# A change to a kernel

A Trainium2 kernel in raw Bass. Each change is traced through the code before it is run; then its result is given, and at the end why.

## The inputs

From the reference program:

~~~python
D_MODEL = 2048
BATCH = 1
SEQ = 256
DEPTH = 1
CHUNK = 64
N_META = 16
Q_BLOCK = 128
EPS = 1e-6
D_SSM = D_MODEL // 2
SSM_GROUP = 16
N_SSM_GROUPS = D_SSM // SSM_GROUP
SSM_STATE = 64
DT_MIN = 1e-3
DT_MAX = 1e-1
MLA_HEADS = 8
QK_NOPE = 128
QK_ROPE = 64
V_HEAD = 128
Q_LORA = 512
KV_LORA = 256
D_ATTN = MLA_HEADS * V_HEAD
ROPE_BASE = 10000.0
D_MIX = D_SSM + D_ATTN
D_IN = D_SSM + Q_LORA + KV_LORA + QK_ROPE
D_FF = 5504
CONV_W = 3
_first_inputs = first_inputs
_narrow_inputs = first_inputs
DEPTH_2 = 2
HEAD_DIM = 128
N_MIXERS = 4
HEADS_PER_MIXER = D_MODEL // HEAD_DIM // N_MIXERS
GROUP_WIDTH = HEADS_PER_MIXER * HEAD_DIM
MIX_WIDTH = N_MIXERS * GROUP_WIDTH
ROPE_THETA = 500000.0
ROPE_FRACTION = 4
NSA_KV_WIDTH = HEAD_DIM
NSA_CMP_BLOCK = 32
NSA_CMP_STRIDE = 16
NSA_CMP_HIDDEN = 256
NSA_SLC_BLOCK = 64
NSA_TOPK = 16
NSA_LOCAL_BLOCKS = 2
NSA_WINDOW = 512
DIFF_QK_DIM = HEAD_DIM // 2
D_FF_2 = 5632
CONV_WIDTH = 3
NEG_INF = -1e30
FORCE_SCORE = 1e9
def setup_inputs(seed=0):
    out = dict(first_inputs(seed))
    for name, value in second_inputs(seed + 1).items():
        if name != "x":
            out[name + "_2"] = value
    return out
def setup_inputs(seed=0):
    import zlib
    import numpy as np
    out = dict(_drawn_inputs(seed))
    spreads = {}
    factors = {'lam_re': 3.229,
     'norm_mix_pre_2': 8.0,
     'norm_mix_post_2': 8.0,
     'norm_mlp_pre_2': 8.0,
     'norm_mlp_post_2': 8.0,
     'nsa_pe_k_2': 8.0,
     'nsa_pe_v_2': 8.0,
     'nsa_cmp_k1_2': 8.0,
     'nsa_cmp_k2_2': 8.0,
     'nsa_cmp_v1_2': 8.0,
     'nsa_cmp_v2_2': 7.11,
     'fox_forget_bias_2': 8.0,
     'diff_lambda_2': 8.0,
     'diff_norm_2': 64.0,
     'mlp_conv_b_2': 28.234}
    for name, (base, spread) in spreads.items():
        noise = np.random.default_rng([zlib.crc32(name.encode()), seed]).standard_normal(out[name].shape)
        drawn = base * np.exp(spread * noise) if base else spread * noise
        out[name] = jnp.asarray(drawn.astype(out[name].dtype))
    for name, factor in factors.items():
        out[name] = (out[name] * factor).astype(out[name].dtype)
    return out
~~~

## The kernel

This version passes the check below. Parts that the changes do not touch are left out, as marked.

~~~python
import math
from contextlib import ExitStack
import concourse.bass as bass
import numpy as np
from concourse import mybir
F32 = mybir.dt.float32
F32R = mybir.dt.float32r
ALU = mybir.AluOpType
ACT = mybir.ActivationFunctionType
P = 128
D = 2048
DC = D // P
# ... lines 13 to 17 left out
T1 = META + SEQ
# ... lines 19 to 23 left out
QT1 = ((0, 80), (80, 128), (208, 64))
PAIRS = 32
J1 = T1 // 4
ANGLES = (1, 2, 3, 4, 8, 16, 32, 64, 128, 256)
SPANS = [(2 ** j, min(2 ** j, J1 - 2 ** j)) for j in range(7)]
S0 = 4
LATE = (2, 6, 10)
KEYS1 = (80, 208, 272)
# ... lines 32 to 41 left out
TOKW = 272
# ... lines 43 to 47 left out
        at = [slots + h for h in range(halves)]
# ... lines 49 to 84 left out
    at = 0
# ... lines 86 to 104 left out
TK = T1 - META + 2
# ... lines 106 to 112 left out
    at = 0
# ... lines 114 to 173 left out
    def at(self, name, shape, offset, dtype=F32):
        self.serial += 1
        return self.nc.alloc_sbuf_tensor_at(f"{name}_{self.serial}", shape, dtype, offset=self.base + offset)
R_RAW = 0
R_WHI = R_RAW + RAW * TILE * 4
R_X = R_WHI + RAW * TILE * 4
CH = T1 * 4
R_XN = R_X + 16 * CH
R_F = R_XN + 32 * CH
R_Y = R_F + 32 * CH
R_C = R_Y + 16 * CH
R_C_SIZE = NC2 * 4 + 64
R_V = R_C + (R_C_SIZE + 31) // 32 * 32
R_S = R_V + (max(NV1, NV2) * 4 + 31) // 32 * 32
R_END = 212864
def build(nc, ins, outs, dbg=None, upto=None):
    ctx = ExitStack()
    with ctx:
        b = Builder(nc, ctx)
        assert R_S + 24000 < R_END, (R_S, R_END)
        sem = lambda n: ctx.enter_context(nc.semaphore(n))
# ... lines 195 to 206 left out
        A = [ctx.enter_context(nc.psum_tensor(f"att{s}", [P, 512], F32)) for s in range(4)]
        stream = ins["stream"]
        class Phase:
# ... lines 210 to 216 left out
            def sem(self, name):
                s = nc.alloc_semaphore(f"{self.name}_{name}")
                self.sems.append(s)
                return s
# ... lines 221 to 231 left out
        xT = b.at("xT", [P, DC, T1], R_X)
# ... lines 233 to 236 left out
        u1 = b.at("u", [P, 16, T1], R_Y)
        cur = {"c": c1, "map": C1}
        def cst(name, n):
            return cur["c"][:, cur["map"][name]:cur["map"][name] + n]
# ... lines 241 to 247 stand in the diff
        kvl = b.at("kv_lo", [P, 2, T1], R_XN + 10 * CH, F32R)
        qn = b.at("q_nope", [P, 8, T1], R_XN + 12 * CH)
        qp = b.at("q_pe", [P, 4, T1], R_XN + 20 * CH)
        kn = b.at("k_nope", [P, 8, T1], R_XN + 24 * CH)
        by_cos_ = b.at("rope_a", [P, 2, T1], R_XN)
        by_sin_ = b.at("rope_b", [P, 2, T1], R_XN + 2 * CH)
# ... lines 254 to 260 stand in the diff
        tc_ = b.at("c_products", [P, 2, 4, 4, 16], R_S + 2048)
        lat = b.at("latent", [P, 7, T1], R_S + 4096)
        kr = b.at("k_rope", [P, T1], R_S + 12288)
        R_W = R_S + 12288 + CH
        rotated = b.at("rotated", [P, 2, 4, J1], R_W)
        scanned = b.at("scanned", [P, 2, 4, J1], R_W + 2 * CH)
        dec = b.at("decay", [P, 4, J1], R_W + 4 * CH)
        xs = b.at("states", [P, 2, 2, 4, J1 + 1], R_W + 5 * CH)
        R_W2 = R_W + 5 * CH + 64 * (J1 + 1)
        rstd0 = b.at("rstd_in", [P, T1], R_W2)
        rstd_q = b.at("rstd_qa", [P, T1], R_W2 + CH)
        sql = b.at("sq_latent", [P, 2, T1], R_W2 + 2 * CH)
# ... lines 273 to 280 stand in the diff
        tz = b.at("taps", [P, 2, 4, P], R_F + 16384)
        ub = [b.at("u_block", [P, BLK], at) for at in (R_F + 20480, R_W2 + 4 * CH)]
        vt = b.at("u_steps", [P, 8, 4, 16], R_F + 20480 + CH)
        vp = b.at("y_steps", [P, 4, P], R_F + 22528 + CH)
        braw = b.at("b_raw", [P, 2, PAIRS, 16], R_F + 24576 + CH)
# ... lines 286 to 297 left out
        NA = len(ANGLES)
        s5raw = b.at("s5_raw", [P, 96], R_Q)
        sm = b.at("s5_small", [P, 8, PAIRS], R_Q + 384)
        pt_ = b.at("power_tmp", [P, 4, PAIRS, 3], R_Q + 384 + 1024)
# ... lines 302 to 308 stand in the diff
        def rotations(eng, h, tmp, part, level, first=0, last=len(SPANS)):
            cos, sin = (tab[:, a, 16 * h:16 * h + 16, :] for a in range(2))
            if first == 0:
                eng.memset(cos[:, :, 0:1], 1.0)
                eng.memset(sin[:, :, 0:1], 0.0).then_inc(level, 1)
            for j in range(first, last):
                k, w = SPANS[j]
                eng.wait_ge(level, j + 1)
                eng.tensor_tensor(cos[:, :, k:k + w], cos[:, :, 0:w], turn(0, j, h, w), ALU.mult)
                eng.tensor_tensor(tmp[:, 0, :, 0:w], sin[:, :, 0:w], turn(1, j, h, w), ALU.mult)
                eng.tensor_tensor(sin[:, :, k:k + w], cos[:, :, 0:w], turn(1, j, h, w), ALU.mult)
                eng.tensor_tensor(tmp[:, 1, :, 0:w], sin[:, :, 0:w], turn(0, j, h, w), ALU.mult).then_inc(part, 1)
                eng.wait_ge(part, j + 1)
                eng.tensor_tensor(cos[:, :, k:k + w], cos[:, :, k:k + w], tmp[:, 0, :, 0:w], ALU.subtract)
                eng.tensor_tensor(sin[:, :, k:k + w], sin[:, :, k:k + w], tmp[:, 1, :, 0:w], ALU.add).then_inc(level, 1)
        units = [(h, i) for h in range(HEADS1) for i in range(3)]
        U = len(units)
        with Phase("front") as ph:
            (s5_in, v_in, c_in, c_rest, s5_rest, eps_set, dt_done, decay, mag_done, angles_done, sines, step, powers, early_to,
             early_part, zeroed, late_to, late_part, d_in, x_paired, c_neg, dec_done, c_part, c_done, bparted, x_done) = (ph.sem(k) for k in (
# ... lines 329 to 331 left out
            (x_high, x_low, x_squared, x_summed, rooted, inverted, l_squared, l_added, l_summed, l_high, l_low, made, by_cos,
             swapped, by_sin) = (ph.sem(k) for k in (
                 "x_high", "x_low", "x_squared", "x_summed", "rooted", "inverted", "l_squared", "l_added", "l_summed", "l_high",
                 "l_low", "made", "by_cos", "swapped", "by_sin"))
            (b_part, b_done, e_made, e_kept, b_turned, b_kept, shifted, t_done, v_turned, v_kept, ub_turned, ub_kept, fed, parts,
# ... lines 337 to 344 stand in the diff
            gain = lambda name, c: v1[:, V1[name] + c:V1[name] + c + 1]
            ident = lambda k: cst("ident", 128)[0:k, 0:k]
            pair = lambda c: slice(4 * c, 4 * c + 4)
            half = lambda g: slice(64 * g, 64 * g + 64)
            @ph.block.sync
            def _(sp):
# ... lines 351 to 372 left out
                sp.wait_ge(x_summed, 8)
# ... lines 374 to 380 left out
                sp.dma_start(xT[:, :, :], ins["hT"].rearrange("p (c t) -> p c t", c=DC)).then_inc(reloaded, 16)
                sp.wait_ge(reloaded, 16)
            @ph.block.gpsimd
            def _(pool):
# ... lines 385 to 397 stand in the diff
                    else:
                        pool.wait_ge(mag_done, 4)
# ... lines 400 to 425 left out
                def back(c):
# ... lines 427 to 434 left out
                        pool.wait_ge(read, c - 1)
                    pool.tensor_tensor(xs[:, c % 2, 0, :, 1:J1 + 1], back_[:, 0, :, :], back_[:, 1, :, :], ALU.subtract)
# ... lines 437 to 449 stand in the diff
                            x = lat[:, 0, :] if i == 0 else qp[:, i - 1, :]
                            pool.wait_ge(bank_free, USE0["q_b", 2] + 4)
                            if i >= 2:
                                pool.wait_ge(bank_free, USE0["rope", 0] + i - 1)
                            pool.tensor_tensor(by_cos_[:, i % 2, :], x, cst("cos", T1), ALU.mult).then_inc(by_cos, 1)
# ... lines 455 to 459 left out
            def _(pe):
# ... lines 461 to 464 left out
                def in_step(n, c):
                    at = slice(c * P, c * P + P)
                    return step3(bank(USE0["in", n])[:, 0:T1], whi[:, slot(n), at], wlo[:, slot(n), at], xh[:, c, :], xl[:, c, :],
# ... lines 468 to 474 stand in the diff
                    if c >= 2:
# ... lines 476 to 544 left out
                def side(n):
                    c, odd = divmod(n - S0, 2)
                    if odd:
                        if 0 <= c < 8:
                            turn_v(c)
                        if 0 <= c - 1 < 8:
                            readout(c - 1)
                        if 0 <= c < 8:
                            feed(c)
                    else:
                        if 0 <= c - 2 < 8:
                            turn_y(c - 2)
                        if 0 <= c < 8:
                            taps(c)
                            turn_b(c)
                            shift(c)
                            turn_u(c)
# ... lines 562 to 575 stand in the diff
                    pe.wait_ge(w_lo, n + 1)
                    if USE0["in", n] >= 4:
                        pe.wait_ge(bank_free, USE0["in", n] - 3)
                    for c in range(DC):
                        m = in_step(n, c)
                    m.then_inc(w_used, 1)
                    if n == 14:
# ... lines 583 to 585 left out
                        pe.matmul(bank(use)[:, 0:T1], cst("ones", 128), sql[:, 0, :], start=True, stop=True).then_inc(l_summed, 1)
                    side(n)
                for i in range(3):
# ... lines 589 to 601 left out
                    if i == 0:
# ... lines 603 to 605 left out
                        pe.matmul(bank(use)[:, 0:T1], cst("ones", 128), sql[:, 0, :], start=True, stop=True).then_inc(l_summed, 1)
# ... lines 607 to 646 left out
                def scores(u):
# ... lines 648 to 652 left out
                    if u >= 2:
                        pe.wait_ge(masked, u - 1)
                    pe.matmul(A[u % 2][0:nq, 0:nk], qn[:, h, q0:q0 + nq], kn[:, h, 0:nk], start=True, stop=False, skip_group_check=True)
                    pe.matmul(A[u % 2][0:nq, 0:nk], qp[rows, h // 2, q0:q0 + nq], kr[rows, 0:nk], start=False, stop=True,
                              skip_group_check=True).then_inc(scored, 1)
                def turn_p(u):
                    h, i = units[u]
                    nq = QT1[i][1]
# ... lines 661 to 672 stand in the diff
                    nq = QT1[i][1]
                    pe.wait_ge(copied, u + 1)
                    if u == 0:
                        pe.wait_ge(bank_free, UB)
                    if u >= 2:
                        pe.wait_ge(taken, u - 1)
# ... lines 679 to 681 left out
                    m.then_inc(valued, 1)
# ... lines 683 to 693 left out
            def _(act):
# ... lines 695 to 708 left out
                def keep_t(c):
                    act.wait_ge(shifted, c + 1)
                    if c == 0:
                        act.wait_ge(zeroed, 3)
# ... lines 713 to 738 left out
                def side(n):
                    c, odd = divmod(n - S0, 2)
                    if odd:
                        if 0 <= c < 8:
                            keep_ub(c)
                        if 0 <= c - 1 < 8:
                            keep_vp(c - 1)
                    else:
                        if 0 <= c - 2 < 6:
                            finish(c - 2)
                        if 0 <= c < 8:
                            keep_b(c)
                            keep_t(c)
                            keep_v(c)
# ... lines 753 to 760 left out
                act.wait_ge(v_in, 16)
                for c in range(DC):
# ... lines 763 to 778 stand in the diff
                for n in range(NB):
                    if n >= 1:
                        hi(n + 2)
                    i = n - 8
                    if 1 <= i < 5:
# ... lines 784 to 786 left out
                        act.activation(sql[:, min(i, 2) - 1, :], lat[:, i, :], ACT.Square).then_inc(l_squared, 1)
                    if n == 14:
# ... lines 789 to 793 left out
                        for e in range(2):
                            act.activation(sql[:, e, :], lat[:, 5 + e, :], ACT.Square).then_inc(l_squared, 1)
# ... lines 796 to 802 left out
                def weigh(u):
                    h, i = units[u]
                    nq, nk = QT1[i][1], KEYS1[i]
                    act.wait_ge(maxed, u + 1)
                    if u >= 3:
                        act.wait_ge(p_turned, u - 2)
                    act.activation(Pr[0:nq, u % 3, 0:nk], Sm[0:nq, u % 2, 0:nk], ACT.Exp, bias=st[0:nq, 1, u % 4:u % 4 + 1],
                                   accum_out=st[0:nq, 2, u % 4:u % 4 + 1]).then_inc(expd, 1)
                def copy_turned(u):
                    h, i = units[u]
                    nq = QT1[i][1]
                    act.wait_ge(p_turned, u + 1)
                    if u >= 2:
                        act.wait_ge(valued, u - 1)
# ... lines 817 to 828 left out
            def _(dve):
# ... lines 830 to 834 left out
                def lo(n):
                    wide = TILE if n < NB else PLAN1[n - NB][2]
                    dve.wait_ge(w_hi, n + 1)
                    dve.tensor_tensor(wlo[:, slot(n), 0:wide], raw[:, slot(n), 0:wide], whi[:, slot(n), 0:wide].bitcast(F32),
                                      ALU.subtract).then_inc(w_lo, 1)
# ... lines 840 to 860 left out
                def factors():
                    dve.wait_ge(sines, 1)
                    dve.wait_ge(mag_done, 4)
                    for a in range(2):
                        m = dve.tensor_tensor(pwc[:, a, :, :], mags[:, :, :].rearrange("p k q -> p q k"),
                                              trig[:, a, 0:4, :].rearrange("p k q -> p q k"), ALU.mult)
                    m.then_inc(powers, 1)
                    dve.wait_ge(powers, 1)
                    dve.tensor_tensor(DEN, lr_, lr_, ALU.mult)
                    link(dve.tensor_tensor(T_A, li_, li_, ALU.mult))
                    dve.tensor_scalar(T_B, pwc[:, 0, :, 0], -1.0, None, ALU.add)
                    link(dve.tensor_tensor(DEN, DEN, T_A, ALU.add))
                    link(dve.reciprocal(DEN, DEN))
                    dve.tensor_tensor(FR, T_B, lr_, ALU.mult)
                    link(dve.tensor_tensor(T_A, pwc[:, 1, :, 0], li_, ALU.mult))
                    link(dve.tensor_tensor(FR, FR, T_A, ALU.add))
                    dve.tensor_tensor(FI, pwc[:, 1, :, 0], lr_, ALU.mult)
                    link(dve.tensor_tensor(T_A, T_B, li_, ALU.mult))
                    link(dve.tensor_tensor(FI, FI, T_A, ALU.subtract))
                    dve.tensor_tensor(pwb[:, 0, :, 0], FR, DEN, ALU.mult).then_inc(powers, 1)
                    dve.tensor_tensor(pwb[:, 1, :, 0], FI, DEN, ALU.mult).then_inc(powers, 1)
                    dve.wait_ge(powers, 3)
                    f = lambda a: pwb[:, a, :, 0:1].to_broadcast([P, PAIRS, 3])
                    for k, (x, y) in enumerate(((0, 0), (1, 1), (0, 1), (1, 0))):
                        m = dve.tensor_tensor(pt_[:, k, :, :], pwc[:, y, :, 0:3], f(x), ALU.mult)
                    m.then_inc(powers, 1)
                    dve.wait_ge(powers, 4)
                    dve.tensor_tensor(pwb[:, 0, :, 1:4], pt_[:, 0, :, :], pt_[:, 1, :, :], ALU.subtract).then_inc(powers, 1)
                    dve.tensor_tensor(pwb[:, 1, :, 1:4], pt_[:, 2, :, :], pt_[:, 3, :, :], ALU.add).then_inc(powers, 1)
                def b_powers(c):
                    wide = lambda f: f.unsqueeze(3).to_broadcast([P, 4, 4, 16])
                    over = lambda f: f.unsqueeze(2).to_broadcast([P, 4, 4, 16])
                    br, bi = over(braw[:, 0, pair(c), :]), over(braw[:, 1, pair(c), :])
                    pr, pi = wide(pwb[:, 0, pair(c), :]), wide(pwb[:, 1, pair(c), :])
                    if c == 0:
                        dve.wait_ge(s5_rest, 32)
                        dve.wait_ge(zeroed, 4)
                        dve.wait_ge(powers, 6)
                    else:
                        dve.wait_ge(b_turned, 2 * c)
                        dve.wait_ge(e_made, c)
                    for part, (x, y, op) in enumerate(((br, bi, ALU.subtract), (bi, br, ALU.add))):
                        dve.tensor_tensor(tb_[:, 0, :, :, :], x, pr, ALU.mult)
                        dve.tensor_tensor(tb_[:, 1, :, :, :], y, pi, ALU.mult).then_inc(b_part, 1)
                        dve.wait_ge(b_part, 2 * c + part + 1)
                        for g in range(2):
                            m = dve.tensor_tensor(wpre[half(g), part, :, half(g)],
                                                  tb_[half(g), 0, :, :, :].rearrange("p q k c -> p q (k c)"),
                                                  tb_[half(g), 1, :, :, :].rearrange("p q k c -> p q (k c)"), op)
                        m.then_inc(b_done, 1)
                        dve.wait_ge(b_done, 2 * c + part + 1)
                def keep_taps(c):
                    dve.wait_ge(e_made, c + 1)
                    if c == 0:
                        dve.wait_ge(d_in, 16)
                    else:
                        dve.wait_ge(shifted, c)
                    dve.tensor_tensor(taps_[:, :], A[2][:, 0:64], dm[:, 64 * c:64 * c + 64], ALU.add).then_inc(e_kept, 1)
# ... lines 919 to 944 left out
                def side(n):
                    c, odd = divmod(n - S0, 2)
                    if odd:
                        if 0 <= c < 8:
                            states(c)
                    else:
                        if 0 <= c < 8:
                            keep_taps(c)
                        if 0 <= c < 7:
                            b_powers(c + 1)
                        if c - 2 in (6, 7):
                            copy_y(c - 2)
# ... lines 957 to 972 left out
                for c in range(DC):
                    dve.wait_ge(x_high, c + 1)
# ... lines 975 to 982 stand in the diff
                    if n >= 1:
                        lo(n + 2)
                    dve.wait_ge(w_used, n + 1)
                    if n == 0:
# ... lines 987 to 1003 stand in the diff
                        invert(rstd_q[:, :], 2)
# ... lines 1005 to 1020 left out
                for j in range(8):
                    dve.wait_ge(made, 13 + j)
                    dve.tensor_tensor(kn[:, j, :], bank(USE0["k_b", 0] + j)[:, 0:T1], rstd0[:, :], ALU.mult).then_inc(bank_free, 1)
                dve.wait_ge(swapped, 1)
                dve.tensor_copy(rstd_t[:, 0:3], bank(USE0["rstd_t", 0])[:, 0:3]).then_inc(bank_free, 1)
                for i in range(5):
                    dve.wait_ge(swapped, i + 2)
                    dve.tensor_tensor(by_sin_[:, i % 2, :], bank(USE0["rope", 0] + i)[:, 0:T1], cst("sin", T1), ALU.mult).then_inc(by_sin, 1)
# ... lines 1029 to 1034 left out
                side(18)
                for j in range(6):
                    dve.wait_ge(made, 21 + j)
                    if j == 0:
                        dve.wait_ge(c_done, 16)
# ... lines 1040 to 1047 stand in the diff
                    dve.wait_ge(scored, u + 1)
                    if u >= 2:
                        dve.wait_ge(expd, u - 1)
                    dve.tensor_tensor_reduce(Sm[0:nq, u % 2, 0:nk], A[u % 2][0:nq, 0:nk], cst(("mask0", "mask1", "zero")[i], nk)[0:nq],
                                             1.0, -3e38, ALU.add, ALU.max, st[0:nq, 0, u % 4:u % 4 + 1]).then_inc(masked, 1)
# ... lines 1053 to 1066 stand in the diff
                    dve.wait_ge(valued, u + 1)
                    if u == 0:
                        dve.wait_ge(x_done, 8)
                    dve.tensor_copy(u1[:, 8 + h, q0:q0 + nq], G[u % 2][:, 0:nq]).then_inc(taken, 1)
                for s in range(U + 4):
                    if s < U:
                        mask(s)
                    if 1 <= s < U + 1:
# ... lines 1075 to 1080 stand in the diff
        gp = b.at("g_pair", [P, 2, 8, TK], R_XN, F32R)
        xp1 = b.at("x_pair1", [P, 2, DC, TK], R_XN, F32R)
        op1 = b.at("out_pair1", [P, 2, DC, TK], R_F, F32R)
        fp1 = b.at("f_pair1", [P, 2, DC, T2], R_F, F32R)
        gate = b.at("gate", [P, 4, TK], R_S)
# ... lines 1086 to 1101 left out
        keep = slice(T1 - TK, T1)
        tail = slice(META, T1)
        last = len(PASSES1) - 1
        with Phase("back") as ph:
            (made, g_high, g_low, a_high, a_low, gated, z_done, s_high, s_low, a_squared, a_summed, squared, summed, x_done,
             x_high, x_low, x_squared, x_summed, rooted, inverted, parted, u_copied, u_added, u_scaled, ident, conv, acted,
             hid_done, f_high, f_low, halved, y_squared, gathered, y_summed, v_loaded) = (ph.sem(k) for k in (
# ... lines 1109 to 1134 left out
            def _(pe):
# ... lines 1136 to 1159 left out
                def sum_x(c):
                    pe.wait_ge(x_squared, c + 1)
                    pe.matmul(A[2][:, 0:TK], cst("ones", 128), sq1[:, c % 4, :], start=(c == 0), stop=(c == DC - 1)).then_inc(x_summed, 1)
# ... lines 1163 to 1337 left out
            def _(dve):
                def lo(n):
                    dve.wait_ge(w_hi, n + 1)
                    dve.tensor_tensor(wlo[:, slot(n), 0:wide_of(n)], raw[:, slot(n), 0:wide_of(n)],
                                      whi[:, slot(n), 0:wide_of(n)].bitcast(F32), ALU.subtract).then_inc(w_lo, 1)
# ... lines 1343 to 1452 left out
        cur.update(c=c2, map=C2)
# ... lines 1454 to 1460 left out
        R_B = R_S + 12288
# ... lines 1462 to 1476 left out
        v4c = b.at("v4_c", [P, 2, 512], R_B + 8192)
        rope_a = b.at("rope_a2", [P, 2, T2], R_B)
        rope_b = b.at("rope_b2", [P, 2, T2], R_B + 2048)
        hidh = b.at("cmp_hidden_hi", [P, 4, 128], R_B + 4096, F32R)
# ... lines 1481 to 1487 stand in the diff
        BW = 512 + 7 * CMPW
        tbh = b.at("blocks_hi", [P, 2, BW], R_F + 4096, F32R)
        kvc = b.at("kv_compress", [P, 2, T1], R_F + 4096 + 4992)
# ... lines 1491 to 1514 left out
        def half_units():
            causal = lambda i: cst("causal", 256)[:, (1 - i) * P:256]
            key_tiles = lambda i: [(0, P), (P, P)][:i + 1]
            units = []
            for h in range(4):
                for i in range(2):
                    nk = (i + 1) * P
# ... lines 1522 to 1528 left out
            for h in range(4):
                for i in range(2):
                    q = slice(i * P, (i + 1) * P)
                    nk = (i + 1) * P
# ... lines 1533 to 1540 left out
            for h in range(4):
                for i in range(2):
                    nk = (i + 1) * P
# ... lines 1544 to 1555 left out
        def layer(l):
            units = half_units()
# ... lines 1558 to 1574 left out
            n0 = N1 + l * N2
            u0 = U1 + l * USES2
# ... lines 1577 to 1589 stand in the diff
                     "x_low", "x_squared", "x_summed", "r_turned", "u_copied", "u_scaled", "ident", "conv", "acted", "hid_done",
                     "f_high", "f_low", "d_half", "halved", "v_loaded", "gathered"))
                c_loaded = ph.sem("c_loaded") if l == 0 else None
# ... lines 1593 to 1614 left out
                def _(pool):
# ... lines 1616 to 1625 left out
                    for c in range(14):
# ... lines 1627 to 1629 left out
                        pool.tensor_tensor(rope_a[:, c % 2, :], rope_in[c], cst(rope_of(c)[1], T2), ALU.mult).then_inc(by_cos, 1)
                    join(1)
                @ph.block.tensor
                def _(pe):
# ... lines 1634 to 1636 left out
                    def sum_x(c, e):
                        pe.wait_ge(x_squared, DC * e + c + 1)
                        pe.matmul(A[1][:, 0:T2], cst("ones", 128), sq[:, c % 4, :], start=(c == 0), stop=(c == DC - 1)).then_inc(x_summed, 1)
# ... lines 1640 to 1644 left out
                    def join(e):
# ... lines 1646 to 1652 left out
                        for c in range(DC):
                            pe.wait_ge(x_low, DC * e + c + 1)
# ... lines 1655 to 1672 left out
                    def turn_rope(c):
# ... lines 1674 to 1678 left out
                        pe.matmul(A[c % 2][:, 0:T2], cst(rope_of(c)[0], 128), rope_in[c], start=True, stop=True).then_inc(swapped, 1)
                    def scores(u):
# ... lines 1681 to 1689 left out
                        if u >= 2:
                            pe.wait_ge(masked, u - 1)
                        for j, (left, right, c0) in enumerate(x["scores"]):
                            m = pe.matmul(A[u % 2][:, c0:c0 + right.shape[-1]], left, right, start=(j == 0),
                                          stop=(j == len(x["scores"]) - 1), skip_group_check=True)
# ... lines 1695 to 1705 stand in the diff
                        pe.wait_ge(copied, u + 1)
                        if x["first"] and x["group"] >= 1:
                            pe.wait_ge(taken, x["group"])
                        for j, (k0, kn) in enumerate(x["keys"]):
                            m = pe.matmul(A[3][:, 0:P], x["values"][j], PT[0:kn, u % 2, j * P:(j + 1) * P],
                                          start=(x["first"] and j == 0), stop=(x["last"] and j == len(x["keys"]) - 1))
                        m.then_inc(valued, 1)
                    def stick(q):
# ... lines 1714 to 1721 left out
                        if 1 <= q < 5:
# ... lines 1723 to 1729 left out
                            pe.matmul(A[2][:, 256:STICK], cst("tri_ge", P), s[:, 256:STICK], start=True, stop=True).then_inc(z_sum, 1)
# ... lines 1731 to 1739 left out
                    def side(z):
                        if z is None:
                            return
                        if z < 6:
                            turn_rope(z)
                        if z == 8:
                            pe.wait_ge(lm, 1)
                            pe.matmul(A[2][:, 0:2], cst("ones", 128), lamb[:, 0:2], start=True, stop=True).then_inc(lm, 1)
                        if Z_ROPE <= z < Z_ROPE + 8:
                            turn_rope(z - Z_ROPE + 6)
                        s = z - Z_UNIT
                        if 0 <= s < U:
                            scores(s)
                        if 2 <= s < U + 2:
                            turn(s - 2)
                        if 3 <= s < U + 3:
                            value(s - 3)
                        n = z - Z_NORM
                        if 1 <= n < 5:
                            pe.wait_ge(squared, n)
                            if n >= 3:
                                pe.wait_ge(d_rooted, n - 2)
                            pe.matmul(A[n % 2][:, 0:T2], cst("ones", 128), sqd[:, n - 1, :], start=True, stop=True).then_inc(rms_sum, 1)
                        q, odd = divmod(z - Z_STICK, 2)
                        if odd and 0 <= q < 6:
                            stick(q)
# ... lines 1766 to 1772 left out
                    for n, (kind, k, wide, mid, end) in enumerate(PLAN2):
# ... lines 1774 to 1792 left out
                        elif kind in ("at", "bv", "cv", "dv"):
                            cols, per, nk = (TOKW, 7, (7, 7, 2)[k]) if kind == "at" else (512, 4, 4)
# ... lines 1795 to 1844 left out
                        elif kind == "w2":
                            if k == 0:
                                pe.wait_ge(z_low, 4)
                            for e in range(4):
                                pe.wait_ge(bank_free, u0 + use + e - 3)
                                for j in range(4):
                                    lo = (4 * e + j) * P
# ... lines 1852 to 1896 left out
                def _(act):
# ... lines 1898 to 1904 left out
                    def weigh(u):
                        x = units[u]
                        nk = x["nk"]
# ... lines 1908 to 1912 left out
                    def copy_turned(u):
# ... lines 1914 to 1917 left out
                        kn = x["keys"][0][1]
# ... lines 1919 to 1949 left out
                    def side(z):
# ... lines 1951 to 2064 left out
                def _(dve):
                    def lo(n):
                        if n0 + n >= n_all:
                            return
                        wide = wide_of(n)
                        dve.wait_ge(w_hi, n0 + n + 1)
                        dve.tensor_tensor(wlo[:, slot(n), 0:wide], raw[:, slot(n), 0:wide],
                                          whi[:, slot(n), 0:wide].bitcast(F32), ALU.subtract).then_inc(w_lo, 1)
# ... lines 2073 to 2116 left out
                    def mask(u):
                        x = units[u]
                        nk = x["nk"]
                        dve.wait_ge(scored, u + 1)
                        if u >= 2:
                            dve.wait_ge(expd, u - 1)
                        dve.tensor_tensor_reduce(Sm[:, u % 2, 0:nk], A[u % 2][:, 0:nk], x["mask"], -1.0, 3e38, ALU.add, ALU.min,
                                                 st[:, 0, u % 4:u % 4 + 1]).then_inc(masked, 1)
                    def weigh(u):
                        x = units[u]
                        r = st[:, 3, u % 4:u % 4 + 1]
                        dve.wait_ge(expd, u + 1)
                        dve.reciprocal(r, st[:, 2, u % 4:u % 4 + 1]).then_inc(inv, 1)
                        if x["factor"] is not None:
                            if u == first_of[0]:
                                dve.wait_ge(gated, 1)
                            if u < first_of[0]:
                                dve.wait_ge(lm, 5)
# ... lines 2135 to 2145 stand in the diff
                        if x["last"] and x["mixer"] != 3:
                            count += 1
                            hi_of[i] = count
                    def take(u):
# ... lines 2150 to 2153 left out
                        if x["mixer"] == 3:
                            dve.wait_ge(valued, u + 1)
                            dve.tensor_copy(od[:, x["h"], q], A[3][:, 0:P]).then_inc(taken, 1)
                            return
                        dve.wait_ge(taken_hi, hi_of[u])
                        at = (slice(None), 4 * x["mixer"] + x["h"], q)
                        dve.tensor_tensor(fl2[at], A[3][:, 0:P], fh2[at].bitcast(F32), ALU.subtract).then_inc(taken, 1)
                    def stick(q):
                        if q < 4:
# ... lines 2163 to 2170 left out
                            dve.tensor_tensor(s, s, cst("past", STICK), ALU.mult).then_inc(z_cut, 1)
                            if h >= 2:
                                dve.wait_ge(z_value, h - 1)
                            dve.tensor_tensor(zmask[:, h % 2, :], z, cst("past_neg", STICK), ALU.add).then_inc(z_masked, 1)
# ... lines 2175 to 2183 left out
                    def side(z):
# ... lines 2185 to 2518 left out
def constants():
    f = np.float32
    eye, ones = np.eye(P, dtype=f), np.ones((P, P), f)
    pos = np.arange(T1)
    chunk = np.where(pos < META, 0, 1 + (pos - META) // 64)
    inv = (f(1.0) / (f(10000.0) ** (np.arange(0, ROPE1, 2, dtype=f) / f(ROPE1)))).astype(f)
    cos, sin = _tables(pos, inv, 64)
    masks = []
    for (q0, nq), nk in list(zip(QT1, KEYS1))[:2]:
# ... lines 2528 to 2536 left out
    for rot, block in ((32, 128), (16, 64)):
        inv = (f(500000.0) ** (-np.arange(0, rot, 2, dtype=f) / f(rot))).astype(f)
# ... lines 2539 to 2569 left out
~~~

## The check

Each version is built for the chip and then run in the instruction-level simulator with its race detector on. The run must end, and the outputs must be finite and agree with the reference within bounds. A version can fail by a data race, a semaphore race, a deadlock, NaN or inf, wrong values, a read of memory that it has not written, or a refusal by the build. The simulator fills memory that was never written with NaN and refuses most reads of bytes that still belong to an earlier tile. The race detector takes semaphore waits and drains, with what follows from them, as order. Queue order serves between TensorE's matmuls and transposes, except in the row-tile case below; on another engine it does not order a compute instruction's write after an earlier compute instruction's read, whatever the distance. It also counts as data races, when nothing orders them, two engines on one PSUM bank and 32-partition quadrant, reads included; two matmuls from different row tiles of one tiling mode into one bank and quadrant; and two Pool instructions in which different Q7 cores both read or both write the same 16 partitions, the cores being counted from each operand's start partition. A wait on an engine's compute instruction covers its earlier compute instructions. Most reads of SBUF or PSUM bytes last written under another tensor's name are refused, padding included.

## Change 1, to the kernel above

~~~diff
--- before.py
+++ after.py
@@ -241,7 +241,7 @@
         NB = TILES1["w_in"] + TILES1["q_b"] + TILES1["kv_b"]
         UB = USES0
         BLK = 4 * J1
-        sq0 = b.at("sq0", [P, 8, T1], R_Y + 8 * CH)
+        sq0 = [b.at("sq0", [P, 8, T1], at) for at in (R_Y, R_S + 4096)]
         qah = b.at("qa_hi", [P, 4, T1], R_XN, F32R)
         qal = b.at("qa_lo", [P, 4, T1], R_XN + 4 * CH, F32R)
         kvh = b.at("kv_hi", [P, 2, T1], R_XN + 8 * CH, F32R)
@@ -254,7 +254,6 @@
         Sm = b.at("masked", [P, 2, T1], R_XN)
         Pr = b.at("probs", [P, 3, T1], R_XN + 2 * CH)
         PT = b.at("probs_t", [P, 2, 3 * 128], R_XN + 5 * CH)
-        dg = b.at("diag", [P, 2, 128], R_XN + 5 * CH + 3072)
         st = b.at("stats", [P, 4, 4], R_XN + 5 * CH + 4096)
         vv = b.at("values", [P, 3, 1024], R_S)
         tb_ = b.at("b_products", [P, 2, 4, 4, 16], R_S)
@@ -273,8 +272,8 @@
         assert R_W2 + 5 * CH <= R_END - 64
         rstd_t = b.at("rstd_kv_tok", [P, 4], R_V + NV1 * 4 + 24)
         mags = b.at("magnitudes", [P, 4, PAIRS], R_V + NV1 * 4 + 56)
-        tmp_early = b.at("table_tmp_early", [P, 2, 16, 32], R_W)
-        tmp_late = b.at("table_tmp_late", [P, 2, 16, 32], R_S + 4096)
+        tmp_early = b.at("table_tmp_early", [P, 2, 16, 32], R_S + 4096)
+        tmp_late = b.at("table_tmp_late", [P, 2, 16, 32], R_S + 4096 + 3 * CH)
         wpre = b.at("b_powers", [P, 2, 4, P], R_F)
         wbt = b.at("b_turned", [P, 2, 4, P], R_F + 4096)
         wc = b.at("c_powers", [P, 2, 2, 4, P], R_F + 8192)
@@ -302,7 +301,7 @@
         ang = b.at("angle", [P, NA * PAIRS], R_F)
         cnt = b.at("turns", [P, 2, NA * PAIRS], R_F + 2048)
         red = b.at("reduced", [P, 2, NA * PAIRS], R_F + 2048 + 4096)
-        trig = b.at("sines", [P, 2, NA, PAIRS], R_F + 2048 + 8192)
+        trig = b.at("sines", [P, 2, NA, PAIRS], R_W2 + CH)
         key_tiles = (((0, 80, 0),), ((0, 128, 0), (128, 80, 1)), ((0, 128, 0), (128, 16, 1), (144, 128, 2)))
         windows = (0, 128, T1 - 128)
         turn = lambda a, j, h, w: trig[:, a, 3 + j, 16 * h:16 * h + 16].unsqueeze(2).to_broadcast([P, 16, w])
@@ -337,8 +336,8 @@
              turned_, scan, read, vp_kept, y_turned, y_done, y_copied) = (ph.sem(k) for k in (
                  "b_part", "b_done", "e_made", "e_kept", "b_turned", "b_kept", "shifted", "t_done", "v_turned", "v_kept",
                  "ub_turned", "ub_kept", "fed", "parts", "turned", "scan", "read", "vp_kept", "y_turned", "y_done", "y_copied"))
-            (scored, masked, maxed, expd, inv, diag, p_turned, copied, valued, taken, reloaded) = (ph.sem(k) for k in (
-                "scored", "masked", "maxed", "expd", "inv", "diag", "p_turned", "copied", "valued", "taken", "reloaded"))
+            (scored, masked, maxed, expd, inv, normed, p_turned, copied, valued, taken, reloaded) = (ph.sem(k) for k in (
+                "scored", "masked", "maxed", "expd", "inv", "normed", "p_turned", "copied", "valued", "taken", "reloaded"))
             x_in = [ph.sem(f"x_in{k}") for k in range(4)]
             slot = lambda n: n % RAW
             bank = lambda use: G[use % 4]
@@ -385,13 +384,13 @@
                 pool.memset(xs[:, :, :, :, 0:1], 0.0).then_inc(zeroed, 1)
                 pool.memset(dec[:, :, 0:1], 0.0).then_inc(zeroed, 1)
                 pool.memset(tz[:, :, :, :], 0.0).then_inc(zeroed, 1)
+                pool.wait_ge(sines, 1)
+                pool.memset(wpre[:, :, :, :], 0.0).then_inc(zeroed, 1)
                 for k in range(8):
                     pool.wait_ge(x_squared, 2 * k + 2)
-                    pool.tensor_tensor(sq0[:, 2 * k % 8, :], sq0[:, 2 * k % 8, :], sq0[:, (2 * k + 1) % 8, :], ALU.add).then_inc(x_paired, 1)
+                    pool.tensor_tensor(sq0[k // 4][:, 2 * k % 8, :], sq0[k // 4][:, 2 * k % 8, :], sq0[k // 4][:, 2 * k % 8 + 1, :], ALU.add).then_inc(x_paired, 1)
                 pool.wait_ge(s5_rest, 32)
                 pool.tensor_scalar(craw[:, 1, :, :], craw[:, 1, :, :], -1.0, None, ALU.mult).then_inc(c_neg, 1)
-                pool.wait_ge(sines, 1)
-                pool.memset(wpre[:, :, :, :], 0.0).then_inc(zeroed, 1)
                 def decay_of(c):
                     if c >= 1:
                         pool.wait_ge(scan, 2 * c)
@@ -437,13 +436,13 @@
                     pool.tensor_tensor(xs[:, c % 2, 1, :, 1:J1 + 1], back_[:, 2, :, :], back_[:, 3, :, :], ALU.add).then_inc(x_done, 1)
                 decay_of(0)
                 pool.wait_ge(x_low, DC)
-                rotations(pool, 1, tmp_late, late_part, late_to)
-                pool.wait_ge(early_to, len(SPANS) + 1)
+                pool.wait_ge(x_summed, 8)
+                rotations(pool, 0, tmp_early, early_part, early_to)
                 pool.memset(wc[:, :, :, :, :], 0.0).then_inc(zeroed, 1)
                 pool.wait_ge(zeroed, 5)
                 c_powers(0)
                 for c in range(8):
-                    if c == 7:
+                    if c == 6:
                         pool.wait_ge(made, 12)
                         pool.wait_ge(c_rest, 16)
                         for i in range(5):
@@ -468,7 +467,7 @@
                                  c == 0, c == DC - 1)
                 def sum_x(c):
                     pe.wait_ge(x_paired, c + 1)
-                    pe.matmul(A[0][:, 0:T1], cst("ones", 128), sq0[:, 2 * c % 8, :], start=(c == 0), stop=(c == 7)).then_inc(x_summed, 1)
+                    pe.matmul(A[0][:, 0:T1], cst("ones", 128), sq0[c // 4][:, 2 * c % 8, :], start=(c == 0), stop=(c == 7)).then_inc(x_summed, 1)
                 def taps(c):
                     pe.wait_ge(b_done, 2 * c + 2)
                     pe.wait_ge(c_neg, 1)
@@ -562,14 +561,17 @@
                 pe.wait_ge(c_in, 16)
                 for n in range(2):
                     pe.wait_ge(w_lo, n + 1)
-                for c in range(DC):
+                    for c in range(8):
+                        pe.wait_ge(x_low, c + 1)
+                        in_step(n, c)
+                for c in range(8, DC):
                     pe.wait_ge(x_low, c + 1)
                     for n in range(2):
                         m = in_step(n, c)
                         if c == DC - 1:
                             m.then_inc(w_used, 1)
-                    if c >= 5 and c % 2:
-                        sum_x(c // 2 - 2)
+                    if c < 14:
+                        sum_x(c - 8)
                 sum_x(6)
                 sum_x(7)
                 for n in range(2, 15):
@@ -661,12 +663,11 @@
                     if u == 0:
                         pe.wait_ge(vp_kept, 7)
                         pe.wait_ge(ub_kept, 8)
-                    pe.wait_ge(diag, u + 1)
+                    pe.wait_ge(normed, u + 1)
                     if u >= 2:
                         pe.wait_ge(copied, u - 1)
                     for j, (k0, n, _) in enumerate(key_tiles[i]):
-                        m = pe.matmul(A[2 + u % 2][0:n, j * 128:j * 128 + nq], Pr[0:nq, u % 3, k0:k0 + n], dg[0:nq, u % 2, 0:nq],
-                                      start=True, stop=True)
+                        m = pe.transpose(A[2 + u % 2][0:n, j * 128:j * 128 + nq], Pr[0:nq, u % 3, k0:k0 + n], ident(nq))
                     m.then_inc(p_turned, 1)
                 def value(u):
                     h, i = units[u]
@@ -763,16 +764,15 @@
                     if c % 4 == 0:
                         act.wait_ge(x_in[c // 4], 16)
                     act.activation(xh[:, c, :], xT[:, c, :], ACT.Copy, scale=gain("mix", c)).then_inc(x_high, 1)
-                    if c >= 8 and c % 2 == 0:
-                        act.wait_ge(x_summed, c // 2 - 3)
-                    act.activation(sq0[:, c % 8, :], xT[:, c, :], ACT.Square).then_inc(x_squared, 1)
+                    act.activation(sq0[c // 8][:, c % 8, :], xT[:, c, :], ACT.Square).then_inc(x_squared, 1)
                     if c == 3:
                         hi(0)
+                        act.wait_ge(angles_done, 1)
+                        act.activation(trig[:, :, :, :].rearrange("p a m q -> p (a m q)"), red[:, :, :].rearrange("p a n -> p (a n)"),
+                                       ACT.Sin).then_inc(sines, 1)
+                    if c == 7:
                         hi(1)
                 hi(2)
-                act.wait_ge(angles_done, 1)
-                act.activation(trig[:, :, :, :].rearrange("p a m q -> p (a m q)"), red[:, :, :].rearrange("p a n -> p (a n)"),
-                               ACT.Sin).then_inc(sines, 1)
                 act.wait_ge(x_summed, 8)
                 act.wait_ge(eps_set, 1)
                 root(rstd0[:, :], A[0], D)
@@ -975,8 +975,12 @@
                     low(xl[:, c, :], xT[:, c, :], gain("mix", c), xh[:, c, :]).then_inc(x_low, 1)
                     if c == 3:
                         lo(0)
+                    if c == 7:
                         lo(1)
+                    if c == 11:
+                        factors()
                 lo(2)
+                b_powers(0)
                 invert(rstd0[:, :], 1)
                 dve.wait_ge(x_squared, DC)
                 for n in range(15):
@@ -987,17 +991,17 @@
                         dve.wait_ge(inverted, 1)
                     dst = u1[:, n, :] if n < 8 else lat[:, n - 8, :]
                     dve.tensor_tensor(dst, bank(USE0["in", n])[:, 0:T1], rstd0[:, :], ALU.mult).then_inc(bank_free, 1)
-                    if n == 1:
-                        factors()
-                        b_powers(0)
-                    if 2 <= n < 6:
-                        rotations(dve, 0, tmp_early, early_part, early_to, (0, 4, 5, 6)[n - 2], (4, 5, 6, 7)[n - 2])
+                    if 5 <= n < 9:
+                        rotations(dve, 1, tmp_late, late_part, late_to, (0, 4, 5, 6)[n - 5], (4, 5, 6, 7)[n - 5])
                     if 11 <= n <= 13:
                         add_squares(n - 9)
                     if n == 14:
+                        keep_taps(5)
                         for c in range(4):
                             latent(c)
-                    side(n)
+                        b_powers(6)
+                    else:
+                        side(n)
                 for i in range(3):
                     lo(17 + i)
                     if i == 0:
@@ -1040,8 +1044,6 @@
                     dve.tensor_scalar(vv[:, j // 2, (j % 2) * 512:(j % 2) * 512 + 512], bank(USE0["v_b", 0] + j)[:, :],
                                       rstd_t[:, j // 2:j // 2 + 1], None, ALU.mult).then_inc(bank_free, 1)
                 side(19)
-                lo(20)
-                lo(21)
                 def mask(u):
                     h, i = units[u]
                     nq, nk = QT1[i][1], KEYS1[i]
@@ -1053,14 +1055,13 @@
                     dve.wait_ge(masked, u + 1)
                     dve.tensor_scalar(st[0:nq, 1, u % 4:u % 4 + 1], st[0:nq, 0, u % 4:u % 4 + 1], -1.0, None, ALU.mult).then_inc(maxed, 1)
                 def weigh(u):
-                    nq = QT1[units[u][1]][1]
+                    i = units[u][1]
+                    nq, nk = QT1[i][1], KEYS1[i]
                     r = st[0:nq, 3, u % 4:u % 4 + 1]
                     dve.wait_ge(expd, u + 1)
                     dve.reciprocal(r, st[0:nq, 2, u % 4:u % 4 + 1]).then_inc(inv, 1)
                     dve.wait_ge(inv, u + 1)
-                    if u >= 2:
-                        dve.wait_ge(p_turned, u - 1)
-                    dve.tensor_scalar(dg[0:nq, u % 2, 0:nq], cst("ident", nq)[0:nq], r, None, ALU.mult).then_inc(diag, 1)
+                    dve.tensor_scalar(Pr[0:nq, u % 3, 0:nk], Pr[0:nq, u % 3, 0:nk], r, None, ALU.mult).then_inc(normed, 1)
                 def out(u):
                     h, i = units[u]
                     q0, nq = QT1[i]
@@ -1075,6 +1076,8 @@
                         weigh(s - 1)
                     if s >= 4:
                         out(s - 4)
+                    if s in (12, 18):
+                        lo(20 + s // 18)
                     if s in LATE:
                         side(20 + LATE.index(s))
         v2 = b.at("vec2", [P, NV2], R_V)
@@ -1481,7 +1484,6 @@
         hidl = b.at("cmp_hidden_lo", [P, 4, 128], R_B + 6144, F32R)
         hidg = b.at("cmp_hidden", [CMPW, 2, 256], R_B + 8192)
         Pr = b.at("probs2", [P, 3, T2], R_B + 12288)
-        dg = b.at("diag2", [P, 2, 128], R_B + 15360)
         absz = b.at("abs_z", [P, 2, STICK], R_B)
         soft = b.at("softplus", [P, 2, STICK], R_B + 3072)
         zmask = b.at("z_masked", [P, 2, STICK], R_B + 6144)
@@ -1577,13 +1579,13 @@
             n_all = N1 + LAYERS * N2
             with Phase(f"layer{l}") as ph:
                 (swapped, by_cos, by_sin, added, padded, summed, high, low, gated, fx, fe, fl_, lm, hidden, hidden_t,
-                 hidden_hi, hidden_lo, scored, masked, expd, inv, diag, turned, copied, valued, taken_hi, taken, squared,
+                 hidden_hi, hidden_lo, scored, masked, expd, inv, normed, turned, copied, valued, taken_hi, taken, squared,
                  rms_sum, d_rooted, chain, d_high, d_low, part_done, z_scored, z_abs, z_log, z_plus, z_cut, z_masked, z_sum, z_arg,
                  z_weigh, z_value, z_high, z_low, y_squared, y_summed, rooted, inverted, scaled, joined, x_high, x_low,
                  x_squared, x_summed, r_turned, u_copied, u_scaled, ident, conv, acted, hid_done, f_high, f_low, d_half,
                  halved, v_loaded, gathered) = (ph.sem(k) for k in (
                      "swapped", "by_cos", "by_sin", "added", "padded", "summed", "high", "low", "gated", "fx", "fe", "fl", "lm",
-                     "hidden", "hidden_t", "hidden_hi", "hidden_lo", "scored", "masked", "expd", "inv", "diag", "turned",
+                     "hidden", "hidden_t", "hidden_hi", "hidden_lo", "scored", "masked", "expd", "inv", "normed", "turned",
                      "copied", "valued", "taken_hi", "taken", "squared", "rms_sum", "d_rooted", "chain", "d_high", "d_low",
                      "part_done", "z_scored", "z_abs", "z_log", "z_plus", "z_cut", "z_masked", "z_sum", "z_arg", "z_weigh",
                      "z_value", "z_high", "z_low", "y_squared", "y_summed", "rooted", "inverted", "scaled", "joined", "x_high",
@@ -1695,11 +1697,11 @@
                         m.then_inc(scored, 1)
                     def turn(u):
                         x = units[u]
-                        pe.wait_ge(diag, u + 1)
+                        pe.wait_ge(normed, u + 1)
                         if u >= 1:
                             pe.wait_ge(copied, u)
                         for j, (k0, kn) in enumerate(x["keys"]):
-                            m = pe.matmul(A[2][0:kn, j * P:(j + 1) * P], Pr[:, u % 3, k0:k0 + kn], dg[:, u % 2, :], start=True, stop=True)
+                            m = pe.transpose(A[2][0:kn, j * P:(j + 1) * P], Pr[:, u % 3, k0:k0 + kn], cst("ident", P))
                         m.then_inc(turned, 1)
                     def value(u):
                         x = units[u]
@@ -2135,11 +2137,9 @@
                             dve.wait_ge(inv, at_recip[u] - 1)
                             dve.tensor_tensor(r, r, x["factor"], ALU.mult).then_inc(inv, 1)
                         dve.wait_ge(inv, at_recip[u])
-                        if u >= 2:
-                            dve.wait_ge(turned, u - 1)
                         keep = x.get("valid")
-                        dve.tensor_scalar(dg[:, u % 2, :], cst("ident", P), r, keep, ALU.mult,
-                                          *([ALU.mult] if keep is not None else [])).then_inc(diag, 1)
+                        dve.tensor_scalar(Pr[:, u % 3, 0:x["nk"]], Pr[:, u % 3, 0:x["nk"]], r, keep, ALU.mult,
+                                          *([ALU.mult] if keep is not None else [])).then_inc(normed, 1)
                     hi_of = [None] * U
                     count = 0
                     for i, x in enumerate(units):
~~~

### Trace

1. Inventory, in diff order.
- `sq0` becomes two 8-row tensors at `R_Y` and `R_S + 4096`. `dg` goes.
- `tmp_early` moves to `R_S + 4096`, `tmp_late` to `R_S + 4096 + 3 * CH`, and `trig` to `R_W2 + CH`.
- Semaphore `diag` becomes `normed`.
- Pool: the `wpre` memset moves up, it builds table half 0 instead of half 1, and rope products move from `c == 7` to `c == 6`.
- PE: the first two tiles are reordered, `sum_x` gets new trips, and `pe.transpose` replaces the diagonal matmul.
- ScalarE: squares no longer wait on `x_summed`, the `Sin` moves to `c == 3`, and `hi(1)` to `c == 7`.
- VectorE: `lo(1)`, `factors`, `b_powers(0)`, half-1 rotations, `keep_taps(5)`/`b_powers(6)` and `lo(20)`, `lo(21)` all move. `Pr` is scaled in place.
- Layers: the same diagonal replacement.

2. Sizes. T1 = 272, so CH = 1088 bytes and J1 = 68. `sq0[1]` is 8704 bytes, R_S+4096..12800. `lat` is 7616, R_S+4096..11712. `kr` starts at R_S+12288. `tmp_early` is 4096 bytes, R_S+4096..8192; `tmp_late` is R_S+7360..11456. `trig` is 2·10·32·4 = 2560 bytes, R_W2+1088..3648, over `rstd_q` and `sql`, and short of `ub[1]` at R_W2+4352. The two temporaries overlap by 832 bytes.

3. Does `sq0` lose an ordering? For c = 0..7 ScalarE fills `sq0[0]`, for 8..15 `sq0[1]`, and no row is reused, so the dropped `x_summed` wait guarded nothing that remains. Pool k = 4 waits `x_squared` 10 and adds rows 0 and 1 of `sq0[1]`. PE `sum_x(4)` waits `x_paired` 5 and reads row 0. k = 7 uses rows 6 and 7 after 16. Trips of `sum_x` are c-8 = 0..5, then 6 and 7: eight increments of `x_summed`, with start at 0 and stop at 7.

4. Who overwrites `sq0`? `u1[:, 0, :]` at R_Y is written after `inverted`. That follows the root, which follows `act.wait_ge(x_summed, 8)`, and PE's sums followed Pool's pairs. `tmp_early` on Pool stands behind the added `pool.wait_ge(x_summed, 8)`. `tmp_late` is first written at n = 5 after `w_used` 6, and PE's sums precede tile 2.

5. Is the 832-byte overlap a race? Pool finishes `rotations(pool, 0, ...)` before `c_powers(0)`. PE's `taps(0)` in side(4) consumes those powers, and VectorE's n = 5 wait on `w_used` 6 follows PE side(4). The rest of `taps` is left out. Ordered. The same chain protects `lat[:, 0, :]` at n = 8.

6. `lat` rows 3..6 over `tmp_late`: the last rotation is at n = 8, and row 3 is written at n = 11. Queue order does not cover a write after a read on VectorE. `b_powers(3)` in side(8) runs `dve.wait_ge(b_done, 2 * c + part + 1)`, a wait on a later VectorE instruction, which covers the rotations.

7. `trig` readers are `factors`, Pool half 0 and VectorE half 1 up to n = 8. The first ScalarE write of `sql` is for `lat[:, 1, :]`, produced at n = 9. That product is issued after rotation n = 8, and PE side(4) brings Pool's reads before it. `rstd_q` comes later still. The placement of `R_Q` is left out.

8. Bytes in R_F. `red` is 6144..8704 and `wc` starts at 8192. Pool now waits `sines` before `wpre` and hence before `wc`. With `trig` gone from there, the removed `early_to` wait before the `wc` memset has no object left. `zeroed` still runs xs, dec, tz = 3, wpre = 4, wc = 5, matching the waits 3, 4 and 5.

9. Do table consumers still see the right half? `states(0)` on VectorE needs half 0, now from Pool. Pool rotations → `c_powers(0)` → PE taps and feed → `states(0)` orders it whatever the hidden waits say. Half 1 is complete at n = 8, and `states(4)` runs in side(13). `back(4)` on Pool follows the scan increments. A hidden wait on `late_to` at c = 0 would block, but the names point to c = 4; those lines are left out.

10. Start-up cycle? ScalarE at c = 3 waits `angles_done`, whose producer is left out; if it sits ahead of the VectorE `low` loop, no cycle forms. `lo(1)` at c = 7 needs `hi(1)` at c = 7. PE n = 0 takes `x_low` 1..8, then n = 1 needs `w_lo` 2, which comes without PE. `factors()` at c = 11 needs `sines` and `mag_done`. `powers` counts 1, 3, 4, 6, and `b_powers(0)` waits 6, plus `zeroed` 4, available once `sines` is up. No ring.

11. Rope at Pool c = 6 waits `made` 12, the third q_b tile. PE side(16) needs powers of c = 6 from VectorE, and side(17) needs `readout(5)`, whose Pool inputs come from trips up to 5. Trips i = 2..4 need VectorE's rope evacuations, printed ahead of its `side(18)`. Powers and states for c = 7 are needed from side(18) on. The tail of Pool's loop is left out, yet nothing printed closes a cycle.

12. n = 14: c = 5, so side(14) is `keep_taps(5)` and `b_powers(6)`; c-2 = 3 calls no copy. Splitting it around `latent` keeps the same work. PE does the latent sum before side(14), so `e_made` 6 is not held by `latent`.

13. In-place scaling. Exp writes `Pr` slot u%3, VectorE waits `expd`, scales 0:nk and raises `normed`; PE waits u+1. For u = 3 ScalarE waits `p_turned` 1, which follows `normed` 1. The dropped `p_turned` wait served `dg` only. In `st` column u%4, `r` is rewritten at u+4 after `expd` u+5, behind `p_turned` u+2, so behind the old read. Transpose operands: nq rows, `ident(nq)`, output [n, nq] in fp32 within one bank; the old product with diag(r) equals scaling rows. Key ranges 80, 208 and 272 equal `KEYS1`.

14. Layers: `Pr[:, u % 3, 0:x["nk"]]` scaled by r and `keep`, both [P,1]; `turned` still follows `normed`, and `copied` guards A[2]. ScalarE's reuse wait is left out, but the three-slot ring needed it before as well.

15. `lo(20)` at s = 12 and `lo(21)` at s = 18 (18 // 18 = 1); s runs to 27. PE uses them in the next phase. SyncE may wait longer, but no printed attention step needs its DMAs.

16. Forecast: each moved buffer has a closing chain. The riskiest new access is `tmp_late` over `tmp_early` across Pool and VectorE, closed by `dve.wait_ge(w_used, n + 1)` at n = 5 behind PE side(4). Residual risk sits in the hidden placement of `R_Q` and Pool's loop tail. A pass is expected.

Verdict before the run: it passes the check (chance of passing: 77 in 100).

### Result

The version failed with a data race.

~~~text
RaceCondition: Single-core race (core 0)
WRITE(table_tmp_late_42_90) without proper synchronization with prior op READ(table_tmp_early_41_89) which is Pool instruction #57, but this WRITE is only synchronized with Pool instructions through #18.
Prior Instruction I-256 :  PL TensorTensor out=[dt.float32@rotation_table_55_103_set+2208:[[4352, 128], [68, 16], [1, 32]]] in=[dt.float32@rotation_table_55_103_set+2208:[[4352, 128], [68, 16], [1, 32]], dt.float32@table_tmp_early_41_89_set+512:[[1024, 128], [1, 512]]] op=AluOpType.add  update:S[front_early_to]++1
Current Instruction I-2985 : DVE TensorTensor out=[dt.float32@table_tmp_late_42_90_set:[[1024, 128], [32, 16]]] in=[dt.float32@rotation_table_55_103_set+3264:[[4352, 128], [68, 16]], dt.float32@sines_66_114_set+432:[[640, 128], [1, 16]]] op=AluOpType.mult 
~~~

## Trying a fix

VectorE's write of `table_tmp_late` is not ordered after Pool's #57, which reads `table_tmp_early`; VectorE is synchronized with Pool only through #18. The writer's span is one column wide, so it is the first product at n = 5; Pool's add has width 32, so j = 5. `tmp_early` covers R_S+4096 to 8192, `tmp_late` starts at R_S+7360: the new offsets share 832 bytes. Step 5 orders them through PE's `taps(0)`, but its printed waits are `b_done` and `c_neg`, neither of which follows Pool's rotations. The repair must show VectorE that half 0 is finished. Separating the offsets would cure this pair; `lat` rows 0 to 3 also lie on `tmp_early`, and `sql` on `trig`. Waiting for all eight `early_to` increments before n = 5 covers these too.

~~~diff
--- before.py
+++ after.py
@@ -992,4 +992,6 @@
                     dst = u1[:, n, :] if n < 8 else lat[:, n - 8, :]
                     dve.tensor_tensor(dst, bank(USE0["in", n])[:, 0:T1], rstd0[:, :], ALU.mult).then_inc(bank_free, 1)
+                    if n == 5:
+                        dve.wait_ge(early_to, len(SPANS) + 1)
                     if 5 <= n < 9:
                         rotations(dve, 1, tmp_late, late_part, late_to, (0, 4, 5, 6)[n - 5], (4, 5, 6, 7)[n - 5])
~~~

The sine memset and seven spans raise `early_to` to exactly 8, and the last increment sits on Pool's last read of `tmp_early`. Pool reaches it after `x_low`, `x_summed` 8 and inputs produced before VectorE's n = 5, so the new wait should close no ring. It takes no space. The remaining risk is a later fault hidden by this one, likely in left-out placements, the earlier rope products or the attention units. Chance of passing: 75 in 100.

The patched version passed the check.

The pass confirms that waiting for `early_to` 8 orders the half-0 reads before `tmp_late`; it was not run on a chip. It cures the fault and keeps the change, but half 1 no longer starts while half 0 is unfinished. "The repair must show VectorE" is too strong: `tmp_late` at `R_S + 8192`, ending where `kr` starts, removes this overlap (not run). Left-out waits may order the `lat` and `sql` pairs already. The reported write is not "the first product at n = 5": its inputs are the sine column and a `sines` column, so it is the first product written into `tmp_late`, after the cosine product.

## Why change 1 failed

The deciding rule is the check's: queue order does not carry between engines, so a write over bytes that another engine has read needs semaphore waits or drains that order it after that read. The Trainium skill's architecture overview calls unsynchronised concurrent access to the same memory by independent engines a real hazard. Before the change, `tmp_early` at `R_W` shared no bytes with `tmp_late`. A chip could corrupt half 0's sines if Pool lags; that timing was not run.

The trace in hindsight. Step 5 went wrong: "PE's `taps(0)` in side(4) consumes those powers". It took the overlap correctly from step 2, then assumed that `taps` reads Pool's `c_powers`. The Pool flag that `taps` is shown to wait on, `c_neg`, is raised by the raw C negation, ahead of `rotations` in Pool's code. The step's last sentence, that the same chain protects `lat[:, 0, :]` at n = 8, rests on the same false link; in the patched version the `early_to` wait orders that write.

Step 9 repeats the link through taps, and step 7 leans on "PE side(4)" for Pool's `trig` reads. Both conclusions may still hold through left-out waits, but not by that argument. Step 16 named the right access as riskiest, but closed it with `dve.wait_ge(w_used, n + 1)`, which brings only PE's earlier work and what that work had waited for.

To carry over. When a change makes scratch buffers of two engines share bytes, find the wait or drain that orders the later write after the last access on the other engine. An indirect chain counts only if each link in it is shown to wait on the instruction it must follow, on a later compute instruction or drain of the same engine, or on an increment issued behind such a wait or drain, and not only on an earlier one.
